# A change to a kernel

A Trainium2 kernel in Tile for eight cores. Each change is traced through the code before it is run; then its result is given, and at the end why.

## The inputs

From the reference program:

~~~python
D_MODEL = 1024
BATCH = 1
SEQ = 512
DEPTH = 1
ATTN_GROUPS = ((128, 1), (512, 4), (2048, 16))
N_ATTN_GROUPS = len(ATTN_GROUPS)
HEADS_PER_GROUP = 6
ATTN_HEADS = N_ATTN_GROUPS * HEADS_PER_GROUP
HEAD_DIM = 64
ATTN_WIDTH = ATTN_HEADS * HEAD_DIM
ATTN_OUT_WIDTH = HEADS_PER_GROUP * HEAD_DIM
REL_BUCKETS = 32
REL_MAX_DISTANCE = 2048
POOL_WINDOWS = (2, 4, 8, 16)
POOL_WIDTH = D_MODEL
POOL_GROUP = POOL_WIDTH // len(POOL_WINDOWS)
SSD_INNER = D_MODEL
SSD_HEAD_DIM = 64
SSD_HEADS = SSD_INNER // SSD_HEAD_DIM
SSD_GROUPS = 2
SSD_STATE = 128
SSD_CONV = 4
SSD_CHUNK = 128
SSD_XBC = SSD_INNER + 2 * SSD_GROUPS * SSD_STATE
D_FF = 2816
FFN_CONV = 3
N_BRANCH = 3
NORM_EPS = 1e-6
IN_SPLIT_SIZES = (ATTN_WIDTH, ATTN_WIDTH, ATTN_WIDTH, POOL_WIDTH, SSD_INNER, SSD_XBC, SSD_HEADS, N_BRANCH * D_MODEL)
IN_WIDTH = sum(IN_SPLIT_SIZES)
kernel_name = "hybrid_gated_dilattn_pool_ssd_trunk"
~~~

The reference program's inputs, by name, type and shape, before any split over the cores:

~~~text
x: bfloat16 [1, 512, 1024]
rel_bias: bfloat16 [32, 18]
ln1_g: bfloat16 [1, 1024]
w_in: bfloat16 [1, 1024, 10128]
b_gate: bfloat16 [1, 3072]
w_a: bfloat16 [1, 384, 1024]
pool_w: bfloat16 [1, 4, 256, 256]
pool_scale: bfloat16 [1, 1024]
w_b: bfloat16 [1, 1024, 1024]
ssd_conv_w: bfloat16 [1, 4, 1536]
ssd_conv_b: bfloat16 [1, 1536]
ssd_dt_bias: bfloat16 [1, 16]
ssd_a_log: bfloat16 [1, 16]
ssd_d: bfloat16 [1, 16]
ssd_norm_w: bfloat16 [1, 1024]
w_c: bfloat16 [1, 1024, 1024]
w_o: bfloat16 [1, 1024, 1024]
ln2_g: bfloat16 [1, 1024]
ffn_w_up: bfloat16 [1, 1024, 5632]
ffn_conv_w: bfloat16 [1, 3, 5632]
ffn_conv_b: bfloat16 [1, 5632]
ffn_w_down: bfloat16 [1, 2816, 1024]
final_g: bfloat16 [1024]
~~~

## The kernel

This version passes the check below. Parts that the changes do not touch are left out, as marked.

~~~python
import math
from contextlib import ExitStack
import numpy as np
import ml_dtypes
import concourse.bass as bass
from concourse import mybir
BF = mybir.dt.bfloat16
F32 = mybir.dt.float32
ALU = mybir.AluOpType
ACT = mybir.ActivationFunctionType
AX = mybir.AxisListType
GROUPS = [list(range(8))]
EPS = 1e-6
NEG = -1.0e30
BUCKETS = 32
MAXDIST = 2048
KT = 8
TOK = 512
OWN = 64
def input_shard_spec():
    eight = ("core_a", "core_b", "hbm")
    return {
        "b_gate": (None, eight),
        "ssd_dt_bias": (None, eight),
        "ssd_a_log": (None, eight),
        "ssd_d": (None, eight),
        "ffn_w_down": (None, eight, None),
    }
def _bucket(dist):
    half = BUCKETS // 2
    nf = np.maximum(dist, 1).astype(np.float32)
    large = half + (np.log(nf / np.float32(half)) / np.float32(math.log(MAXDIST / half))
                    * np.float32(BUCKETS - half)).astype(np.int32)
    return np.where(dist < half, dist, np.minimum(large, BUCKETS - 1))
# ... lines 35 to 37 left out
    for res in range(4):
# ... lines 39 to 48 left out
def _pool_bands():
    out = np.zeros((4, 128, 272), np.float32)
    k = np.arange(128)[:, None]
    t = np.arange(128)[None, :]
    for gi, w in enumerate((2, 4, 8, 16)):
        inside = ((t - k) >= 0) & ((t - k) < w)
        out[gi, :, 0:128] = inside / np.minimum(t + 1, w) - (t == k)
        out[gi, :, 128:256] = inside / w - (t == k)
        far = t[:, :16] + 128 - k
        out[gi, :, 256:272] = ((far >= 0) & (far < w)) / w
    return out.astype(ml_dtypes.bfloat16)
def kernel(tc, ins, outs):
    nc = tc.nc
    pid = nc.partition_id()
    hh = pid // 4
    res = pid % 4
    ds = bass.ds
    def mm(out, lhsT, rhs, start=True, stop=True):
        nc.tensor.matmul(out, lhsT, rhs, start=start, stop=stop)
# ... lines 68 to 70 left out
    scr = nc.dram_tensor("bias_rows", [6 * 1536], BF)
    ET = mybir.EngineType
    with ExitStack() as outer:
        outer.enter_context(tc.manual_schedule(engines={ET.PE, ET.Activation, ET.SP}))
        sb = outer.enter_context(tc.sbuf_pool(name="sb", bufs=1))
        psp = outer.enter_context(tc.psum_pool(name="ps", bufs=8))
        ctx = ExitStack()
        cur = [sb]
        def T(shape, dt, name):
            return cur[0].tile(shape, dt, name=name)
        def PS(shape=(128, 512), dt=F32, name="ps"):
            return psp.tile(list(shape), dt, name=name, tag="ps")
        pw = T([128, 4, 2, 256], BF, "pw")
        wb = T([128, KT, 1024], BF, "wb")
        wc = T([128, KT, 1024], BF, "wc")
        wa = T([96, 4, 1024], BF, "wa")
        wo = T([128, KT, 1024], BF, "wo")
        snd_p = T([128, 8, OWN], BF, "snd_p")
        snd_s = T([128, 8, OWN], BF, "snd_s")
        snd_a = T([96, 2, 8, 16], BF, "snd_a")
        snd_g = T([128, 8, 3, OWN], BF, "snd_g")
        ident = T([128, 128], BF, "ident")
        ones = T([128, 128], BF, "ones")
        mhalf = T([128, 4], F32, "mhalf")
        epsc = T([128, 1], F32, "epsc")
        pv = T([128, 64], F32, "pv")
        frow = T([8, 352], BF, "frow")
        xown = T([64, 1024], BF, "xown")
        rp = T([128, 8, OWN], BF, "rp")
        rs = T([128, 8, OWN], BF, "rs")
        ra = T([96, 8, 2, 16], BF, "ra")
        rg = T([128, 8, 3, OWN], BF, "rg")
        warm = T([128, 4], F32, "warm")
        p1 = ctx.enter_context(tc.sbuf_pool(name="p1", bufs=1))
        cur[0] = p1
        def table(func):
            nc.scalar.activation(warm[:, 1:2], warm[:, 0:1], func)
        def exchange(dst, src, pattern):
            with tc.collective(replica_groups=GROUPS, shared_outs=[dst[:]], sems=1) as cc:
                inc = cc.remote_dma_broadcast_einops(dst[:], src[:], remote_sem=cc.sems[0], rearrange=pattern)
                cc.wait_inc(cc.sems[0], inc, acquire=[dst[:]])
        def share(dst, src, pattern):
            with tc.collective(replica_groups=GROUPS, shared_outs=[d for d in dst], sems=len(dst)) as cc:
                incs = [cc.remote_dma_broadcast_einops(d, o, remote_sem=cc.sems[n], repeat=pattern)
                        for n, (d, o) in enumerate(zip(dst, src))]
                for n, d in enumerate(dst):
                    cc.wait_inc(cc.sems[n], incs[n], acquire=[d])
        SYNC = mybir.DependencyInfo(mybir.DependencyClass.Sync, mybir.DependencyReason.DATA)
        paced = []
        def load(out, in_, depth=2):
            d = nc.sync.dma_start(out=out, in_=in_)
            if len(paced) >= depth:
                tc.add_manual_dep(d.ins, paced[-depth].ins.name, SYNC, reason="paced loads")
            paced.append(d)
            return d
        xin = T([128, 4, 1024], BF, "xin")
        rows1 = T([8, 128], BF, "rows1")
        tab = T([33, 18], BF, "tab")
        nc.scalar.dma_start(out=rows1[:], in_=ins["ln1_g"][0].rearrange("(k p) -> k p", p=128))
        for t in range(4):
            nc.sync.dma_start(out=xin[:, t, :], in_=ins["x"][0, t * 128:(t + 1) * 128, :])
        W = ins["w_in"][0].rearrange("(k p) c -> p k c", p=128)
        wtri = T([128, KT, 384], BF, "wtri")
# ... lines 134 to 139 left out
        frows = PTall[0:6].rearrange("p a b c -> p (a b c)")[:, 0:1536].rearrange("p (m b) -> p m b", b=6)
# ... lines 141 to 152 left out
        load(pw[:], ins["pool_w"][0].rearrange("g (k p) d -> p g k d", p=128))
        for dst, name in ((wb, "w_b"), (wc, "w_c")):
            src = ins[name][0].rearrange("(k p) d -> p k d", p=128)
            for k in range(0, KT, 2):
                load(dst[:, k:k + 2, :], src[:, k:k + 2, :])
        A = ins["w_a"][0]
        load(wa[:, 0:2, :], A[0:192, :].rearrange("(q p) d -> p q d", p=96))
        load(wa[:, 2, :], A[256:352, :])
        load(wa[0:32, 3, :], A[352:384, :], 3)
        load(wa[32:96, 3, :], A[192:256, :], 4)
        anti8 = T([128, 128], BF, "anti8")
        tri = T([128, 128], BF, "tri")
        tgt = T([128, 128], BF, "tgt")
        negm = T([128, 4, 128], BF, "negm")
        nc.vector.memset(warm[:], 1.0)
        nc.vector.memset(epsc[:], EPS)
        nc.vector.memset(ident[:], 0.0)
        nc.vector.memset(anti8[:], 0.0)
        nc.vector.memset(tri[:], 1.0)
        nc.vector.memset(tgt[:], 1.0)
        nc.vector.memset(negm[:], 0.0)
        nc.vector.memset(ones[:], 1.0)
        nc.vector.memset(mhalf[:], -0.5)
        nc.vector.memset(tab[32:33, :], NEG)
        table(ACT.Sqrt)
        nc.gpsimd.affine_select(out=ident[:], in_=ident[:], compare_op=ALU.not_equal, fill=1.0, base=0,
                                pattern=[[-1, 128]], channel_multiplier=1)
        rows = T([16, 128], BF, "rows")
        rows2 = T([35, 128], BF, "rows2")
        head2 = T([128, 3, 2], BF, "head2")
        bands = T([128, 272], BF, "bands")
        nc.gpsimd.dma_start(out=rows[0:4, :], in_=ins["ssd_conv_w"][0][:, ds(pid * 128, 128)])
        nc.gpsimd.dma_start(out=rows[4:8, :], in_=ins["ssd_conv_w"][0][:, ds(hh * 128 + 1024, 128)])
        nc.gpsimd.dma_start(out=rows[8:12, :], in_=ins["ssd_conv_w"][0][:, ds(hh * 128 + 1280, 128)])
        nc.gpsimd.dma_start(out=rows[12:13, :], in_=ins["ssd_conv_b"][:, ds(pid * 128, 128)])
        nc.gpsimd.dma_start(out=rows[13:14, :], in_=ins["ssd_conv_b"][:, ds(hh * 128 + 1024, 128)])
        nc.gpsimd.dma_start(out=rows[14:15, :], in_=ins["ssd_conv_b"][:, ds(hh * 128 + 1280, 128)])
        nc.gpsimd.dma_start(out=head2[:, 0, :], in_=ins["ssd_dt_bias"][0].partition_broadcast(128))
        nc.gpsimd.dma_start(out=bands[:], in_=bands_d[ds(pid // 2, 1), :, :].rearrange("o p c -> (o p) c"))
        nc.gpsimd.affine_select(out=tgt[:], in_=tgt[:], compare_op=ALU.is_gt, fill=0.0, base=0,
# ... lines 193 to 205 left out
        M = T([128, 2, 512], BF, "M")
# ... lines 207 to 217 left out
        with tc.manual_schedule(engines={ET.DVE}):
            def square(t):
                if t % 2 == 0:
                    nc.vector.scalar_tensor_tensor(sgs_all[:].rearrange("p a b -> p (a b)"), xin[:, t, :], 1.0, xin[:, t, :],
                                                   op0=ALU.mult, op1=ALU.mult, accum_out=ss[:, t:t + 1])
                else:
                    nc.scalar.activation(M[:].rearrange("p a b -> p (a b)"), xin[:, t, :], ACT.Square, accum_out=ss[:, t:t + 1])
            def root(t):
                nc.scalar.activation(rstd[:, t:t + 1], ss[:, t:t + 1], ACT.Sqrt, bias=epsc[:], scale=1.0 / 1024)
                nc.vector.reciprocal(rstd[:, t:t + 1], rstd[:, t:t + 1])
                nc.vector.tensor_scalar(dgs[t][:], ident[:], rstd[:, t:t + 1], None, op0=ALU.mult)
            def flip(t):
                for half in range(2):
                    up = PS(name="ups")
                    for k in range(4):
                        kk = half * 4 + k
                        mm(up[:, k * 128:(k + 1) * 128], xin[:, t, kk * 128:(kk + 1) * 128], dgs[t][:])
                    dst = uT[:, half * 4:half * 4 + 4, t * 128:(t + 1) * 128]
                    if half == 0 or t == 3:
                        nc.vector.tensor_tensor(dst, up[:].rearrange("p (k j) -> p k j", k=4),
                                                G1[:, 4 * half:4 * half + 4].unsqueeze(2).to_broadcast([128, 4, 128]), op=ALU.mult)
                    else:
                        for k in range(4):
                            nc.scalar.activation(dst[:, k], up[:, k * 128:(k + 1) * 128], ACT.Copy, scale=G1[:, 4 + k:5 + k])
            square(0)
            root(0)
            square(1)
            root(1)
            square(2)
            square(3)
            root(2)
            root(3)
            for t in range(4):
                flip(t)
        pin = T([128, 4, 128], BF, "pin")
        dtr = T([128, 4, 2], F32, "dtr")
        for t in range(4):
            pp = PS()
            for k in range(KT):
                mm(pp[:, 0:130], uT[:, k, t * 128:(t + 1) * 128], wpd[:, k, :], start=k == 0, stop=k == KT - 1)
            nc.vector.tensor_copy(pin[:, t, :], pp[:, 0:128])
            nc.vector.tensor_tensor(dtr[:, t, :], pp[:, 128:130], head2[:, 0, :], op=ALU.add)
        dt = T([128, 4, 2], F32, "dt")
        nc.scalar.activation(dt[:], dtr[:], ACT.Softplus)
        uTr = T([128, KT, 128], BF, "uTr")
        uv = uT.rearrange("p k (j r) -> p k j r", r=4)
        pv_ps = PS([128, 1024], BF)
        nc.tensor.transpose(pv_ps[:, 0:15], rows[0:15, :], ident[0:15, 0:15])
        nc.vector.tensor_copy(pv[:, 0:15], pv_ps[:, 0:15])
        cdiag = T([128, 12, 128], BF, "cdiag")
        for i in range(12):
            nc.vector.tensor_scalar(cdiag[:, i, :], ident[:], pv[:, i:i + 1], None, op0=ALU.mult)
        for c in range(3):
            bp = PS()
            if c < 2:
                mm(bp[0:6, :], tab[:, 0:6], onehot[:, c * 512:c * 512 + 512])
            else:
                for g in (1, 2):
                    mm(bp[0:6, (g - 1) * 256:g * 256], tab[:, 6 * g:6 * g + 6], onehot[:, (3 + g) * 256:(4 + g) * 256])
            put = nc.scalar.copy if c == 0 else nc.vector.tensor_copy
            put(frows[:, :, 2 * c:2 * c + 2].rearrange("p m b -> p b m"), bp[0:6, :].rearrange("p (b m) -> p b m", b=2))
        nc.scalar.dma_start(out=scr[:].rearrange("(a b) -> a b", b=1536), in_=frows.rearrange("p m b -> p (m b)"))
        for n, name in enumerate(("pool_scale", "ssd_norm_w", "ln2_g", "final_g")):
            src = ins[name] if name == "final_g" else ins[name][0]
            nc.gpsimd.dma_start(out=rows2[n * 8:n * 8 + 8, :], in_=src.rearrange("(k p) -> k p", p=128))
        for s in range(2):
            nc.gpsimd.dma_start(out=frow[s * 4:s * 4 + 3, :], in_=ins["ffn_conv_w"][0][:, ds(pid * 352 + s * 2816, 352)])
            nc.gpsimd.dma_start(out=frow[s * 4 + 3:s * 4 + 4, :], in_=ins["ffn_conv_b"][:, ds(pid * 352 + s * 2816, 352)])
        nc.gpsimd.dma_start(out=xown[:], in_=ins["x"][0, ds(pid * 64, 64), :])
        snd_q = T([128, 2, 4, 2, 128], BF, "snd_q")
        rq = T([128, 8, 2, 128], BF, "rq")
        ebs, Ls = [], []
        def decay(h):
            bc = PS()
            for c in range(4):
                mm(bc[:, c * 128:(c + 1) * 128], abf[:, c, h:h + 1].to_broadcast([128, 128]), tri[:])
            sg = PS()
            mm(sg[:], ident[:], negm[:].rearrange("p c l -> p (c l)"), start=True, stop=False)
            for c in range(4):
                mm(sg[:, c * 128:(c + 1) * 128], abf[:, c, h:h + 1].to_broadcast([128, 128]), tri[:], start=False, stop=c == 3)
            eb = T([128, 512], BF, f"eb{h}")
            nc.scalar.activation(eb[:], bc[:], ACT.Exp)
            sgs = sgs_all[:, h, :].rearrange("p (c l) -> p c l", c=4)
            nc.vector.tensor_tensor(sgs, sg[:].rearrange("p (c l) -> p c l", c=4),
                                    acs[:, :, h].unsqueeze(2).to_broadcast([128, 4, 128]), op=ALU.subtract)
            L = T([128, 512], BF, f"L{h}")
            nc.scalar.activation(L[:], sgs_all[:, h, :], ACT.Exp)
            ebs.append(eb)
            Ls.append(L)
        def tri_proj(b, dsts):
            qp = PS()
            for k in range(KT):
                mm(qp[:], wtri[:, k, b * 128:(b + 1) * 128], uT[:, k, :], start=k == 0, stop=k == KT - 1)
            for n, (h, at) in enumerate(dsts):
                put = nc.scalar.copy if (b + n) % 2 else nc.vector.tensor_copy
                put(snd_q[:, h, :, at, :], qp[:].rearrange("p (j r) -> p r j", r=4))
        tri_proj(0, ((0, 0),))
        d32 = T([128, 1], F32, "d32")
        nc.vector.tensor_copy(d32[:], head2[:, 2, 0:1])
        A2 = T([128, 2], F32, "A2")
        nc.scalar.activation(A2[:], head2[:, 1, :], ACT.Exp)
        nc.vector.tensor_scalar(A2[:], A2[:], -1.0, None, op0=ALU.mult)
        abf = T([128, 4, 2], BF, "abf")
        nc.vector.tensor_tensor(abf[:], dt[:], A2[:].unsqueeze(1).to_broadcast([128, 4, 2]), op=ALU.mult)
        aflat = abf[:].rearrange("p c h -> p (c h)")
        tri_proj(1, ((0, 1), (1, 1)))
        tp = PS()
        mm(tp[:, 0:8], tgt[:], aflat)
        mm(tp[:, 8:16], ones[:], aflat)
        mm(tp[:, 16:24], tri[:], aflat)
        dec = T([128, 2, 4, 2], F32, "dec")
        nc.scalar.activation(dec[:].rearrange("p a c h -> p (a c h)"), tp[:, 0:16], ACT.Exp)
        acs = T([128, 4, 2], F32, "acs")
        nc.vector.tensor_copy(acs[:].rearrange("p c h -> p (c h)"), tp[:, 16:24])
        decay(0)
        tri_proj(2, ((1, 0),))
        decay(1)
        exchange(rq, snd_q[:].rearrange("p h r b j -> p (h r) b j"), "R p S b j -> S p R b j")
        table(ACT.Silu)
        nc.scalar.copy(uTr[:].unsqueeze(3), uv[:, :, :, ds(res, 1)])
        pre = T([128, 515], BF, "pre")
        preg = T([128, 2, 131], BF, "preg")
        bcs = T([128, 2, 128], BF, "bcs")
        bca = T([128, 8, 2, 128], BF, "bca")
        BC = T([128, 2, 512], BF, "BC")
        xs = T([128, 512], BF, "xs")
        zs = T([128, 512], BF, "zs")
        nc.vector.memset(pre[:, 0:3], 0.0)
        bcp = PS()
        for b in range(2):
            for k in range(KT):
                mm(bcp[:, b * 131:(b + 1) * 131], wssd[:, k, 128 + b * 128:256 + b * 128], uTp[:, k, ds(res * 128, 131)],
                   start=k == 0, stop=k == KT - 1)
        nc.vector.tensor_copy(preg[:].rearrange("p b j -> p (b j)"), bcp[:, 0:262])
# ... lines 352 to 354 left out
        nc.vector.tensor_copy(pre[:, 3:515], sp[:])
        gp = PS()
        for b in range(2):
            for j in range(4):
                mm(gp[:, b * 128:(b + 1) * 128], cdiag[:, 4 + b * 4 + j, :], preg[:, b, j:j + 128], start=j == 0, stop=j == 3)
            nc.scalar.activation(bcs[:, b, :], gp[:, b * 128:(b + 1) * 128], ACT.Silu, bias=pv[:, 13 + b:14 + b])
        share([bca[:]], [bcs[:]], "R p b j -> S p R b j")
        nc.vector.tensor_copy(BC[:].rearrange("p b (r j) -> p r b j", r=4), bca[:, ds(hh * 4, 4)])
        dps = PS()
        for m in range(4):
            mm(dps[:, m * 128:(m + 1) * 128], pin[:, m, :], bands[:, 0:128] if m == 0 else bands[:, 128:256],
               start=True, stop=m == 0)
            if m:
                mm(dps[:, m * 128:m * 128 + 16], pin[:, m - 1, :], bands[:, 256:272], start=False, stop=True)
        nc.vector.tensor_copy(snd_p[:].rearrange("p a b -> p (a b)"), dps[:])
        cp = PS()
        for j in range(4):
            mm(cp[:], cdiag[:, j, :], pre[:, j:j + 512], start=j == 0, stop=j == 3)
        nc.scalar.activation(xs[:], cp[:], ACT.Silu, bias=pv[:, 12:13])
        V2 = T([128, 192], BF, "V2")
        vt = T([128, 2, 192], BF, "vt")
        vp = PS()
        for k in range(KT):
            mm(vp[:, 0:192], uTr[:, k, :], wv2[:, k, 0:192], start=k == 0, stop=k == KT - 1)
        nc.vector.tensor_copy(V2[:, 0:128], vp[:, ds(hh * 64, 128)])
        nc.vector.tensor_copy(V2[:, 128:192], vp[:, ds(hh * -128 + 128, 64)])
        vtp = PS([128, 1024], BF)
        for n in range(4):
            nc.tensor.transpose(vtp[:, n * 128:(n + 1) * 128], rq[:, 6 + n // 2, n % 2, :], ident[:])
        vtv = vtp[:, 0:512].rearrange("p (v b j) -> p v b j", v=2, b=2)
        nc.vector.tensor_copy(vt[:, :, 0:128], vtv[:, :, 0, :])
        nc.vector.tensor_copy(vt[:, :, 128:192], vtv[:, :, 1, ds(hh * 64, 64)])
        kall = T([128, 8, 256], BF, "kall")
        vall = T([128, 8, 192], BF, "vall")
        share([kall[:], vall[:]], [rq[:, 3].rearrange("p b j -> p (b j)"), vt[:, 0, :]], "R p f -> S p R f")
        qm = T([128, 3, 128], BF, "qm")
        nc.vector.tensor_scalar(qm[:], rq[:, 0:3, 1, :], side[:], None, op0=ALU.mult)
        exchange(rp, snd_p, "R p S j -> S p R j")
        xT, BT, CT = xs[:], BC[:, 0, :], BC[:, 1, :]
        zp = PS()
        for k in range(KT):
            mm(zp[:], wssd[:, k, 384:512], uT[:, k, :], start=k == 0, stop=k == KT - 1)
        nc.scalar.activation(zs[:], zp[:], ACT.Silu)
        pv2_ps = PS([128, 1024], BF)
        nc.tensor.transpose(pv2_ps[:, 0:35], rows2[:], ident[0:35, 0:35])
        nc.vector.tensor_copy(pv[:, 15:50], pv2_ps[:, 0:35])
        PSC, NW, G2, GF, BG = (pv[:, 15:23], pv[:, 23:31], pv[:, 31:39], pv[:, 39:47], pv[:, 47:50])
        bgh = T([128, 3], F32, "bgh")
        nc.vector.tensor_scalar(bgh[:], BG, 0.5, None, op0=ALU.mult)
        xtp = PS([128, 1024], BF)
        for c in range(4):
            nc.tensor.transpose(xtp[:, c * 128:(c + 1) * 128], xT[:, c * 128:(c + 1) * 128], ident[:])
        for c in range(3):
            nc.tensor.transpose(xtp[:, 512 + c * 128:512 + (c + 1) * 128], BT[:, c * 128:(c + 1) * 128], ident[:])
        cbp = PS()
        for c in range(4):
# ... lines 411 to 419 left out
        CE = T([128, 2, 512], BF, "CE")
# ... lines 421 to 427 left out
        nc.scalar.dma_start(out=bias[:, 2], in_=bass.AP(v.tensor, v.offset, [[6, 128], [1, 768]]))
        def gate_proj(i):
            gp = PS()
            for k in range(KT):
                mm(gp[:], wgt[:, k, i * 128:(i + 1) * 128], uT[:, k, :], start=k == 0, stop=k == KT - 1)
            th = T([128, 512], BF, f"th{i}")
            nc.scalar.activation(th[:], gp[:], ACT.Tanh, bias=bgh[:, i:i + 1], scale=0.5)
            nc.vector.tensor_scalar(snd_g[:, :, i, :], th[:].rearrange("p (s j) -> p s j", s=8), 0.5, 0.5,
                                    op0=ALU.mult, op1=ALU.add)
        table(ACT.Exp)
        gate_proj(0)
        stp = PS()
        for c in range(3):
            mm(stp[:, c * 128:(c + 1) * 128], Btok[:, c, :], xcd[:, c].rearrange("p h q -> p (h q)"))
        prevf = T([128, 2, 2, 64], F32, "prevf")
        prev = T([128, 3, 2, 64], BF, "prev")
        stv = stp[:, 0:384].rearrange("p (c h q) -> p c h q", c=3, h=2)
        nc.vector.tensor_copy(prev[:, 0], stv[:, 0])
        for c in (1, 2):
            for h in range(2):
                oldh = prevf[:, 0, h] if c == 2 else prev[:, 0, h]
                nc.vector.scalar_tensor_tensor(prevf[:, c - 1, h], oldh, dec[:, 1, c, h:h + 1], stv[:, c, h],
                                               op0=ALU.mult, op1=ALU.add)
            nc.scalar.copy(prev[:, c], prevf[:, c - 1])
        k0s = T([128, 4, 256], BF, "k0s")
        v0s = T([128, 4, 192], BF, "v0s")
        nc.vector.tensor_copy(k0s[:], kall[:, ds(hh * 4, 4), :])
        nc.vector.tensor_copy(v0s[:], vall[:, ds(hh * 4, 4), :])
        def qblk(g, i):
            return rq[64 * i:64 * i + 64, g, 0, :] if i < 2 else qm[:, g, :]
        def kblk(g, i):
            return rq[64 * i:64 * i + 64, 3 + g, 0, :] if i < 2 else rq[:, 3 + g, 1, :]
        rl = T([128, 3], F32, "rl")
        sc = []
        def scores(i):
            s0 = PS()
            mm(s0[:], anti8[:], bias[:, i, :, 0:4].rearrange("p m b -> p b m"), start=True, stop=False)
            k0 = k0s[64 * i:64 * i + 64, :, 0:128] if i < 2 else k0s[:, :, 128:256]
            mm(s0[:], qblk(0, i), k0, start=False, stop=True)
            s1 = PS()
            for g in (1, 2):
                o = s1[:, (g - 1) * 128:g * 128]
                mm(o, anti8[:], bias[:, i, :, 3 + g], start=True, stop=False)
                mm(o, qblk(g, i), kblk(g, i), start=False, stop=True)
            mx = T([128, 4], F32, f"mx{i}")
            nc.vector.reduce_max(mx[:, 0:1], s0[:], axis=AX.X)
            nc.vector.reduce_max(mx[:, 1:2], s1[:, 0:256], axis=AX.X)
            nc.vector.tensor_scalar(mx[:, 2:3], mx[:, 0:1], mx[:, 1:2], -0.125, op0=ALU.max, op1=ALU.mult)
            sc.append((s0, s1, mx))
        def expo(i):
            s0, s1, mx = sc[i]
            P = Pall[:, i]
            l2 = T([128, 2], F32, f"l2{i}")
            nc.scalar.activation(P[:, 0:4].rearrange("p a b -> p (a b)"), s0[:], ACT.Exp, bias=mx[:, 2:3], scale=0.125,
                                 accum_out=l2[:, 0:1])
            nc.scalar.activation(P[:, 4:6].rearrange("p a b -> p (a b)"), s1[:, 0:256], ACT.Exp, bias=mx[:, 2:3],
                                 scale=0.125, accum_out=l2[:, 1:2])
            nc.vector.tensor_tensor(rl[:, i:i + 1], l2[:, 0:1], l2[:, 1:2], op=ALU.add)
            nc.vector.reciprocal(rl[:, i:i + 1], rl[:, i:i + 1])
        def p_transpose(i):
            ptp = PS([128, 1024], BF)
            for b in range(6):
                nc.tensor.transpose(ptp[:, b * 128:(b + 1) * 128], Pall[:, i, b, :], ident[:])
            PT = PTall[:, i]
            nc.vector.tensor_copy(PT.rearrange("p a b -> p (a b)"), ptp[:, 0:768])
            return PT
        def pv_mm(i, PT):
            for b in range(6):
                if b < 4:
                    rhs = v0s[:, b, 64 * i:64 * i + 64]
                else:
                    rhs = vt[:, 1, 64 * i:64 * i + 64] if b == 4 else V2[:, 64 * i:64 * i + 64]
                mm(ops[:, i * 64:(i + 1) * 64], PT[:, b, :], rhs, start=b == 0, stop=b == 5)
        gate_proj(1)
        scores(0)
        expo(0)
        scores(1)
        expo(1)
        yp = PS()
        for h in range(2):
            for c in range(4):
                s = slice(c * 128, (c + 1) * 128)
                o = yp[64 * h:64 * h + 64, s]
                mm(o, xc[:, c, h, :], M[:, h, s], start=True, stop=c == 0)
                if c:
                    mm(o, prev[:, c - 1, h, :], CE[:, h, s], start=False, stop=True)
        yf = T([128, 512], F32, "yf")
        nc.vector.scalar_tensor_tensor(yf[:], xT, d32[:], yp[:], op0=ALU.mult, op1=ALU.add)
        done_s = nc.vector.tensor_tensor(snd_s[:].rearrange("p a b -> p (a b)"), yf[:], zs[:], op=ALU.mult)
        exchange(rs, snd_s, "R p S j -> S p R j")
        scores(2)
        expo(2)
        gate_proj(2)
        exchange(rg, snd_g, "R p S i j -> S p R i j")
        PT0 = p_transpose(0)
        PT1 = p_transpose(1)
        ops = PS()
        pv_mm(0, PT0)
        PT2 = p_transpose(2)
        pv_mm(1, PT1)
        pv_mm(2, PT2)
        On = T([128, 3, 64], BF, "On")
        nc.vector.tensor_tensor(On[:], ops[:, 0:192].rearrange("p (i q) -> p i q", i=3),
                                rl[:].unsqueeze(2).to_broadcast([128, 3, 64]), op=ALU.mult)
        otp = PS([128, 1024], BF)
        onf = On[:].rearrange("p i q -> p (i q)")
        for a in range(2):
            nc.tensor.transpose(otp[0:96, a * 128:(a + 1) * 128], onf[:, a * 96:(a + 1) * 96], ident[:])
        done_a = nc.vector.tensor_copy(snd_a[:].rearrange("p a s j -> p (a s j)"), otp[0:96, 0:256])
        exchange(ra, snd_a, "R p a S j -> S p R a j")
        ctx.close()
        cur[0] = outer.enter_context(tc.sbuf_pool(name="p2", bufs=1, reuse_waits="tile"))
        wup = T([128, KT, 704], BF, "wup")
        wdn = T([128, 3, 1024], BF, "wdn")
        wu = ins["ffn_w_up"][0].rearrange("(k p) c -> p k c", p=128)
        paced.append(done_s)
        src = ins["w_o"][0].rearrange("(k p) d -> p k d", p=128)
        for k in (0, 2, 4, 6):
            load(wo[:, k:k + 2, :], src[:, k:k + 2, :], 1 if k < 4 else 2)
        for s in range(2):
            load(wup[:, :, s * 352:(s + 1) * 352], wu[:, :, ds(pid * 352 + s * 2816, 352)])
        def heat(n):
            hp = PS()
            for _ in range(n):
                mm(hp[:], ones[:], wb[:, 0, 0:512])
        qp = PS()
        for g in range(4):
            for m in range(2):
                for k in range(2):
                    o = (g * 2 + m) * 64
                    mm(qp[:, o:o + 64], pw[:, g, k, m * 128:(m + 1) * 128], rp[:, g * 2 + k, :], start=k == 0, stop=k == 1)
        qT = T([128, KT, OWN], BF, "qT")
        def bc8(v):
            return v.unsqueeze(2).to_broadcast([128, KT, OWN])
        def p8(ps):
            return ps[:].rearrange("p (k j) -> p k j", k=KT)
        nc.vector.tensor_tensor(qT[:], p8(qp), bc8(PSC), op=ALU.mult)
        sq = T([128, KT, OWN], BF, "sq")
        nc.scalar.activation(sq[:], rs[:], ACT.Square)
        ysw = T([128, KT, OWN], BF, "ysw")
        nc.vector.tensor_tensor(ysw[:], rs[:], bc8(NW), op=ALU.mult)
        nps = PS()
        for g in range(2):
            for k in range(4):
                mm(nps[:, g * 64:(g + 1) * 64], ones[:], sq[:, g * 4 + k, :], start=k == 0, stop=k == 3)
        ybp = PS()
        for m in range(8):
            for k in range(KT):
                mm(ybp[:, m * 64:(m + 1) * 64], wb[:, k, m * 128:(m + 1) * 128], qT[:, k, :], start=k == 0, stop=k == KT - 1)
        nrm = T([128, 2, OWN], F32, "nrm")
        nc.scalar.activation(nrm[:].rearrange("p g j -> p (g j)"), nps[:, 0:128], ACT.Sqrt, bias=epsc[:], scale=1.0 / 512)
        nc.vector.reciprocal(nrm[:], nrm[:])
        ysn = T([128, 2, 4, OWN], BF, "ysn")
        nc.vector.tensor_tensor(ysn[:], ysw[:].rearrange("p (g k) j -> p g k j", g=2),
                                nrm[:].unsqueeze(2).to_broadcast([128, 2, 4, OWN]), op=ALU.mult)
        ycp = PS()
        for m in range(8):
# ... lines 585 to 588 left out
        for k in range(KT):
            nc.tensor.transpose(xop[:, k * 64:(k + 1) * 64], xown[:, k * 128:(k + 1) * 128], ident[0:64, 0:64])
        xoT = T([128, KT, OWN], BF, "xoT")
        nc.scalar.copy(xoT[:].rearrange("p k j -> p (k j)"), xop[:, 0:512])
        gate = rg[:].rearrange("p r i j -> p (r i) j")
        t1 = T([128, KT, OWN], F32, "t1")
        t2 = T([128, KT, OWN], F32, "t2")
        nc.vector.tensor_tensor(t1[:], p8(ybp), gate[:, 8:16, :], op=ALU.mult)
        nc.vector.tensor_tensor(t2[:], p8(ycp), gate[:, 16:24, :], op=ALU.mult)
        nc.vector.tensor_tensor(t1[:], t1[:], t2[:], op=ALU.add)
        def p4(ps):
            return ps[:, 0:256].rearrange("p (k j) -> p k j", k=4)
        HALF = (slice(0, 4), slice(4, 8))
        wop = [PS(), PS()]
        for a in range(2):
            mm(wop[a][:, 0:256], ident[:], xoT[:, HALF[a]].rearrange("p k j -> p (k j)"), start=True, stop=False)
        heat(4)
        t0 = T([128, KT, OWN], F32, "t0")
        mg = T([128, KT, OWN], BF, "mg")
# ... lines 608 to 618 left out
        for kh in range(2):
            for a in range(2):
                for m in range(4):
                    for k in range(4 * kh, 4 * kh + 4):
                        mm(wop[a][:, m * 64:(m + 1) * 64], wo[:, k, (4 * a + m) * 128:(4 * a + m + 1) * 128], mg[:, k, :],
                           start=False, stop=k == KT - 1 and m == 3)
        n1p = PS()
        for a in range(2):
            nc.scalar.activation(sq1[:, HALF[a]], p4(wop[a]), ACT.Square)
            nc.vector.tensor_tensor(x1g[:, HALF[a]], p4(wop[a]), G2[:, HALF[a]].unsqueeze(2).to_broadcast([128, 4, OWN]), op=ALU.mult)
            for k in range(4 * a, 4 * a + 4):
                mm(n1p[:, 0:64], ones[:], sq1[:, k, :], start=k == 0, stop=k == KT - 1)
        nr1 = T([128, OWN], F32, "nr1")
        nc.scalar.activation(nr1[:], n1p[:, 0:64], ACT.Sqrt, bias=epsc[:], scale=1.0 / 1024)
        table(ACT.Silu)
        nc.vector.reciprocal(nr1[:], nr1[:])
        u2 = [T([128, 4, OWN], BF, f"u2{a}") for a in range(2)]
        u2a = [T([128, 8, 4, OWN], BF, f"u2a{a}") for a in range(2)]
        for a in range(2):
            last_u2 = nc.vector.tensor_tensor(u2[a][:], x1g[:, HALF[a]], nr1[:].unsqueeze(1).to_broadcast([128, 4, OWN]), op=ALU.mult)
        with tc.collective(replica_groups=GROUPS, shared_outs=[t[:] for t in u2a], sems=2) as cc:
            incs = [cc.remote_dma_broadcast_einops(u2a[a][:], u2[a][:], remote_sem=cc.sems[a], repeat="R p k j -> S p R k j")
                    for a in range(2)]
            for a in range(2):
                cc.wait_inc(cc.sems[a], incs[a], acquire=[u2a[a][:]])
        for a in range(2):
            nc.scalar.copy(x1[:, HALF[a]], p4(wop[a]))
        paced.append(last_u2)
        load(wdn[:, 0:2, :], ins["ffn_w_down"][0][0:256, :].rearrange("(k p) d -> p k d", p=128), 1)
        load(wdn[0:96, 2, :], ins["ffn_w_down"][0][256:352, :], 1)
        fv_ps = PS([128, 1024], BF)
        WID = (128, 128, 96)
        for i in range(3):
            nc.tensor.transpose(fv_ps[0:WID[i], i * 8:(i + 1) * 8], frow[:, i * 128:i * 128 + WID[i]], ident[0:8, 0:8])
        fv = T([128, 3, 8], F32, "fv")
        nc.vector.memset(fv[:], 0.0)
# ... lines 655 to 659 left out
        def up_mm(i, s, a):
            wd = WID[i]
            if a == 0:
                ups[i, s] = PS()
            for k in range(4):
                kk = 4 * a + k
                mm(ups[i, s][0:wd, :], wup[:, kk, s * 352 + i * 128:s * 352 + i * 128 + wd], u2a[a][:, :, k, :],
                   start=kk == 0, stop=kk == KT - 1)
        def ffn_conv(i, s):
            wd = WID[i]
            up = ups[i, s]
            w = lambda j: fv[0:wd, i, s * 4 + j:s * 4 + j + 1]
            H = T([128, 514], BF, f"H{i}{s}")
            nc.vector.memset(H[:, 0:2], 0.0)
            nc.scalar.copy(H[0:wd, 2:514], up[0:wd, :])
            cv = T([128, 512], F32, f"cv{i}{s}")
            nc.scalar.activation(cv[0:wd], up[0:wd, :], ACT.Identity, bias=w(3), scale=w(2))
            nc.vector.scalar_tensor_tensor(cv[0:wd], H[0:wd, 0:512], w(0), cv[0:wd], op0=ALU.mult, op1=ALU.add)
            nc.vector.scalar_tensor_tensor(cv[0:wd], H[0:wd, 1:513], w(1), cv[0:wd], op0=ALU.mult, op1=ALU.add)
            return cv
        def glu(i, ca, cv):
            wd = WID[i]
            sl = T([128, 512], BF, f"sl{i}")
            nc.scalar.activation(sl[0:wd], ca[0:wd], ACT.Silu)
            nc.vector.tensor_tensor(hT[0:wd, i, :], sl[0:wd], cv[0:wd], op=ALU.mult)
# ... lines 685 to 709 left out
        def down(m, i):
            wd = WID[i]
            mm(dps[m][:], wdn[0:wd, i, m * 128:(m + 1) * 128], hT[0:wd, i, :], start=i == 0, stop=i == 2)
# ... lines 713 to 729 left out
        def gather(n):
            rd = PS()
            for c in range(8):
                mm(rd[:, 0:128], ident[:], rcv[n][:, c].rearrange("p d j -> p (d j)"), start=c == 0, stop=c == 7)
            sl2 = slice(2 * n, 2 * n + 2)
            nc.vector.tensor_tensor(x2[:, sl2], rd[:, 0:128].rearrange("p (d j) -> p d j", d=2), x1[:, sl2], op=ALU.add)
            nc.scalar.activation(sq2[:, sl2], x2[:, sl2], ACT.Square)
            nc.vector.tensor_tensor(zf[:, sl2], x2[:, sl2], GF[:, sl2].unsqueeze(2).to_broadcast([128, 2, OWN]), op=ALU.mult)
# ... lines 738 to 752 left out
        def roots():
            for side in range(2):
                p = slice(64 * side, 64 * side + 64)
                nc.scalar.activation(r2[p], s2p[side][p, 0:1], ACT.Sqrt, bias=epsc[p], scale=1.0 / 1024)
            nc.vector.reciprocal(r2[:], r2[:])
# ... lines 758 to 762 left out
        with tc.collective(replica_groups=GROUPS, shared_outs=[t[:] for t in rcv] + [d for d, _ in pieces], sems=9) as cc:
            incs = [cc.remote_dma_broadcast_einops(rcv[n][:], part[n][:], remote_sem=cc.sems[n],
                                                   rearrange="R p d S j -> S p R d j") for n in range(4)]
            for n in range(4):
                cc.wait_inc(cc.sems[n], incs[n], acquire=[rcv[n][:]])
            gather(0)
            gather(1)
# ... lines 770 to 779 left out
            for n in (0, 1, 2, 4, 3):
                cc.wait_inc(cc.sems[4 + n], incs[n], acquire=[pieces[n][0]])
        y = T([128, 8, 512], BF, "y")
        ov = outs[0][0].rearrange("(c p) (h d) -> h p c d", p=64, h=2)
# ... lines 784 to 792 left out
~~~

## The check

Each version is built for the chip and then run in the instruction-level simulator with its race detector on. The run must end, and the outputs must be finite and agree with the reference within bounds. A version can fail by a data race, a semaphore race, a deadlock, NaN or inf, wrong values, a read of memory that it has not written, or a refusal by the build. The simulator fills memory that was never written with NaN and refuses most reads of bytes that still belong to an earlier tile. Tile gives a tile its slot at its first write; tiles of one tag take their slots in the order in which the code first writes them, while other ready work may be reordered; a deadlock over slots is found when the kernel is built. The race detector takes semaphore waits and drains, with what follows from them, as order. Queue order serves between TensorE's matmuls and transposes, except in the row-tile case below; on another engine it does not order a compute instruction's write after an earlier compute instruction's read, whatever the distance. It also counts as data races, when nothing orders them, two engines on one PSUM bank and 32-partition quadrant, reads included; two matmuls from different row tiles of one tiling mode into one bank and quadrant; and two Pool instructions in which different Q7 cores both read or both write the same 16 partitions, the cores being counted from each operand's start partition. A wait on an engine's compute instruction covers its earlier compute instructions. Most reads of SBUF or PSUM bytes last written under another tensor's name are refused, padding included.

## Change 1, to the kernel above

~~~diff
--- before.py
+++ after.py
@@ -101,6 +101,8 @@
         ra = T([96, 8, 2, 16], BF, "ra")
         rg = T([128, 8, 3, OWN], BF, "rg")
         warm = T([128, 4], F32, "warm")
+        yb = T([128, KT, OWN], F32, "yb")
+        blank = T([128, 512], BF, "blank")
         p1 = ctx.enter_context(tc.sbuf_pool(name="p1", bufs=1))
         cur[0] = p1
         def table(func):
@@ -115,6 +117,10 @@
                         for n, (d, o) in enumerate(zip(dst, src))]
                 for n, d in enumerate(dst):
                     cc.wait_inc(cc.sems[n], incs[n], acquire=[d])
+        def heat(n):
+            hp = PS()
+            for _ in range(n):
+                mm(hp[:], ones[:], blank[:])
         SYNC = mybir.DependencyInfo(mybir.DependencyClass.Sync, mybir.DependencyReason.DATA)
         paced = []
         def load(out, in_, depth=2):
@@ -167,11 +173,12 @@
         nc.vector.memset(warm[:], 1.0)
         nc.vector.memset(epsc[:], EPS)
         nc.vector.memset(ident[:], 0.0)
+        nc.vector.memset(blank[:], 0.0)
+        nc.vector.memset(ones[:], 1.0)
         nc.vector.memset(anti8[:], 0.0)
         nc.vector.memset(tri[:], 1.0)
         nc.vector.memset(tgt[:], 1.0)
         nc.vector.memset(negm[:], 0.0)
-        nc.vector.memset(ones[:], 1.0)
         nc.vector.memset(mhalf[:], -0.5)
         nc.vector.memset(tab[32:33, :], NEG)
         table(ACT.Sqrt)
@@ -239,16 +246,19 @@
                     else:
                         for k in range(4):
                             nc.scalar.activation(dst[:, k], up[:, k * 128:(k + 1) * 128], ACT.Copy, scale=G1[:, 4 + k:5 + k])
+            heat(7)
             square(0)
             root(0)
             square(1)
+            square(2)
             root(1)
-            square(2)
             square(3)
             root(2)
             root(3)
             for t in range(4):
                 flip(t)
+                if t < 2:
+                    heat(2)
         pin = T([128, 4, 128], BF, "pin")
         dtr = T([128, 4, 2], F32, "dtr")
         for t in range(4):
@@ -264,9 +274,6 @@
         pv_ps = PS([128, 1024], BF)
         nc.tensor.transpose(pv_ps[:, 0:15], rows[0:15, :], ident[0:15, 0:15])
         nc.vector.tensor_copy(pv[:, 0:15], pv_ps[:, 0:15])
-        cdiag = T([128, 12, 128], BF, "cdiag")
-        for i in range(12):
-            nc.vector.tensor_scalar(cdiag[:, i, :], ident[:], pv[:, i:i + 1], None, op0=ALU.mult)
         for c in range(3):
             bp = PS()
             if c < 2:
@@ -276,7 +283,10 @@
                     mm(bp[0:6, (g - 1) * 256:g * 256], tab[:, 6 * g:6 * g + 6], onehot[:, (3 + g) * 256:(4 + g) * 256])
             put = nc.scalar.copy if c == 0 else nc.vector.tensor_copy
             put(frows[:, :, 2 * c:2 * c + 2].rearrange("p m b -> p b m"), bp[0:6, :].rearrange("p (b m) -> p b m", b=2))
-        nc.scalar.dma_start(out=scr[:].rearrange("(a b) -> a b", b=1536), in_=frows.rearrange("p m b -> p (m b)"))
+        cdiag = T([128, 12, 128], BF, "cdiag")
+        for i in range(12):
+            nc.vector.tensor_scalar(cdiag[:, i, :], ident[:], pv[:, i:i + 1], None, op0=ALU.mult)
+        nc.gpsimd.dma_start(out=scr[:].rearrange("(a b) -> a b", b=1536), in_=frows.rearrange("p m b -> p (m b)"))
         for n, name in enumerate(("pool_scale", "ssd_norm_w", "ln2_g", "final_g")):
             src = ins[name] if name == "final_g" else ins[name][0]
             nc.gpsimd.dma_start(out=rows2[n * 8:n * 8 + 8, :], in_=src.rearrange("(k p) -> k p", p=128))
@@ -286,6 +296,9 @@
         nc.gpsimd.dma_start(out=xown[:], in_=ins["x"][0, ds(pid * 64, 64), :])
         snd_q = T([128, 2, 4, 2, 128], BF, "snd_q")
         rq = T([128, 8, 2, 128], BF, "rq")
+        bca = T([128, 8, 2, 128], BF, "bca")
+        kall = T([128, 8, 256], BF, "kall")
+        vall = T([128, 8, 192], BF, "vall")
         ebs, Ls = [], []
         def decay(h):
             bc = PS()
@@ -304,6 +317,7 @@
             nc.scalar.activation(L[:], sgs_all[:, h, :], ACT.Exp)
             ebs.append(eb)
             Ls.append(L)
+        nc.scalar.copy(uTr[:].unsqueeze(3), uv[:, :, :, ds(res, 1)])
         def tri_proj(b, dsts):
             qp = PS()
             for k in range(KT):
@@ -332,13 +346,22 @@
         decay(0)
         tri_proj(2, ((1, 0),))
         decay(1)
-        exchange(rq, snd_q[:].rearrange("p h r b j -> p (h r) b j"), "R p S b j -> S p R b j")
+        outer.enter_context(tc.manual_schedule(engines={ET.Pool}))
+        legs = outer.enter_context(ExitStack())
+        cc = legs.enter_context(tc.collective(replica_groups=GROUPS, sems=8, shared_outs=[
+            t[:] for t in (rq, bca, kall, vall, rp, rs, rg, ra)]))
+        sent = {}
+        def send(n, dst, src, **pattern):
+            sent[n] = (cc.remote_dma_broadcast_einops(dst, src, remote_sem=cc.sems[n], **pattern), dst)
+        def take(n):
+            cc.wait_inc(cc.sems[n], sent[n][0], acquire=[sent[n][1]])
+        send(0, rq[:], snd_q[:].rearrange("p h r b j -> p (h r) b j"), rearrange="R p S b j -> S p R b j")
+        take(0)
+        send(2, kall[:], rq[:, 3].rearrange("p b j -> p (b j)"), repeat="R p f -> S p R f")
         table(ACT.Silu)
-        nc.scalar.copy(uTr[:].unsqueeze(3), uv[:, :, :, ds(res, 1)])
         pre = T([128, 515], BF, "pre")
         preg = T([128, 2, 131], BF, "preg")
         bcs = T([128, 2, 128], BF, "bcs")
-        bca = T([128, 8, 2, 128], BF, "bca")
         BC = T([128, 2, 512], BF, "BC")
         xs = T([128, 512], BF, "xs")
         zs = T([128, 512], BF, "zs")
@@ -358,8 +381,7 @@
             for j in range(4):
                 mm(gp[:, b * 128:(b + 1) * 128], cdiag[:, 4 + b * 4 + j, :], preg[:, b, j:j + 128], start=j == 0, stop=j == 3)
             nc.scalar.activation(bcs[:, b, :], gp[:, b * 128:(b + 1) * 128], ACT.Silu, bias=pv[:, 13 + b:14 + b])
-        share([bca[:]], [bcs[:]], "R p b j -> S p R b j")
-        nc.vector.tensor_copy(BC[:].rearrange("p b (r j) -> p r b j", r=4), bca[:, ds(hh * 4, 4)])
+        send(1, bca[:], bcs[:], repeat="R p b j -> S p R b j")
         dps = PS()
         for m in range(4):
             mm(dps[:, m * 128:(m + 1) * 128], pin[:, m, :], bands[:, 0:128] if m == 0 else bands[:, 128:256],
@@ -367,6 +389,7 @@
             if m:
                 mm(dps[:, m * 128:m * 128 + 16], pin[:, m - 1, :], bands[:, 256:272], start=False, stop=True)
         nc.vector.tensor_copy(snd_p[:].rearrange("p a b -> p (a b)"), dps[:])
+        send(4, rp[:], snd_p[:], rearrange="R p S j -> S p R j")
         cp = PS()
         for j in range(4):
             mm(cp[:], cdiag[:, j, :], pre[:, j:j + 512], start=j == 0, stop=j == 3)
@@ -384,12 +407,14 @@
         vtv = vtp[:, 0:512].rearrange("p (v b j) -> p v b j", v=2, b=2)
         nc.vector.tensor_copy(vt[:, :, 0:128], vtv[:, :, 0, :])
         nc.vector.tensor_copy(vt[:, :, 128:192], vtv[:, :, 1, ds(hh * 64, 64)])
-        kall = T([128, 8, 256], BF, "kall")
-        vall = T([128, 8, 192], BF, "vall")
-        share([kall[:], vall[:]], [rq[:, 3].rearrange("p b j -> p (b j)"), vt[:, 0, :]], "R p f -> S p R f")
+        send(3, vall[:], vt[:, 0, :], repeat="R p f -> S p R f")
+        take(1)
+        nc.vector.tensor_copy(BC[:].rearrange("p b (r j) -> p r b j", r=4), bca[:, ds(hh * 4, 4)])
+        take(2)
+        take(3)
+        take(4)
         qm = T([128, 3, 128], BF, "qm")
         nc.vector.tensor_scalar(qm[:], rq[:, 0:3, 1, :], side[:], None, op0=ALU.mult)
-        exchange(rp, snd_p, "R p S j -> S p R j")
         xT, BT, CT = xs[:], BC[:, 0, :], BC[:, 1, :]
         zp = PS()
         for k in range(KT):
@@ -448,7 +473,7 @@
                 oldh = prevf[:, 0, h] if c == 2 else prev[:, 0, h]
                 nc.vector.scalar_tensor_tensor(prevf[:, c - 1, h], oldh, dec[:, 1, c, h:h + 1], stv[:, c, h],
                                                op0=ALU.mult, op1=ALU.add)
-            nc.scalar.copy(prev[:, c], prevf[:, c - 1])
+            nc.vector.tensor_copy(prev[:, c], prevf[:, c - 1])
         k0s = T([128, 4, 256], BF, "k0s")
         v0s = T([128, 4, 192], BF, "v0s")
         nc.vector.tensor_copy(k0s[:], kall[:, ds(hh * 4, 4), :])
@@ -498,11 +523,11 @@
                 else:
                     rhs = vt[:, 1, 64 * i:64 * i + 64] if b == 4 else V2[:, 64 * i:64 * i + 64]
                 mm(ops[:, i * 64:(i + 1) * 64], PT[:, b, :], rhs, start=b == 0, stop=b == 5)
-        gate_proj(1)
         scores(0)
         expo(0)
         scores(1)
         expo(1)
+        gate_proj(1)
         yp = PS()
         for h in range(2):
             for c in range(4):
@@ -514,42 +539,9 @@
         yf = T([128, 512], F32, "yf")
         nc.vector.scalar_tensor_tensor(yf[:], xT, d32[:], yp[:], op0=ALU.mult, op1=ALU.add)
         done_s = nc.vector.tensor_tensor(snd_s[:].rearrange("p a b -> p (a b)"), yf[:], zs[:], op=ALU.mult)
-        exchange(rs, snd_s, "R p S j -> S p R j")
+        send(5, rs[:], snd_s[:], rearrange="R p S j -> S p R j")
         scores(2)
         expo(2)
-        gate_proj(2)
-        exchange(rg, snd_g, "R p S i j -> S p R i j")
-        PT0 = p_transpose(0)
-        PT1 = p_transpose(1)
-        ops = PS()
-        pv_mm(0, PT0)
-        PT2 = p_transpose(2)
-        pv_mm(1, PT1)
-        pv_mm(2, PT2)
-        On = T([128, 3, 64], BF, "On")
-        nc.vector.tensor_tensor(On[:], ops[:, 0:192].rearrange("p (i q) -> p i q", i=3),
-                                rl[:].unsqueeze(2).to_broadcast([128, 3, 64]), op=ALU.mult)
-        otp = PS([128, 1024], BF)
-        onf = On[:].rearrange("p i q -> p (i q)")
-        for a in range(2):
-            nc.tensor.transpose(otp[0:96, a * 128:(a + 1) * 128], onf[:, a * 96:(a + 1) * 96], ident[:])
-        done_a = nc.vector.tensor_copy(snd_a[:].rearrange("p a s j -> p (a s j)"), otp[0:96, 0:256])
-        exchange(ra, snd_a, "R p a S j -> S p R a j")
-        ctx.close()
-        cur[0] = outer.enter_context(tc.sbuf_pool(name="p2", bufs=1, reuse_waits="tile"))
-        wup = T([128, KT, 704], BF, "wup")
-        wdn = T([128, 3, 1024], BF, "wdn")
-        wu = ins["ffn_w_up"][0].rearrange("(k p) c -> p k c", p=128)
-        paced.append(done_s)
-        src = ins["w_o"][0].rearrange("(k p) d -> p k d", p=128)
-        for k in (0, 2, 4, 6):
-            load(wo[:, k:k + 2, :], src[:, k:k + 2, :], 1 if k < 4 else 2)
-        for s in range(2):
-            load(wup[:, :, s * 352:(s + 1) * 352], wu[:, :, ds(pid * 352 + s * 2816, 352)])
-        def heat(n):
-            hp = PS()
-            for _ in range(n):
-                mm(hp[:], ones[:], wb[:, 0, 0:512])
         qp = PS()
         for g in range(4):
             for m in range(2):
@@ -562,6 +554,45 @@
         def p8(ps):
             return ps[:].rearrange("p (k j) -> p k j", k=KT)
         nc.vector.tensor_tensor(qT[:], p8(qp), bc8(PSC), op=ALU.mult)
+        ybp = PS()
+        for m in range(8):
+            for k in range(KT):
+                mm(ybp[:, m * 64:(m + 1) * 64], wb[:, k, m * 128:(m + 1) * 128], qT[:, k, :], start=k == 0, stop=k == KT - 1)
+        nc.scalar.copy(yb[:].rearrange("p k j -> p (k j)"), ybp[:])
+        PT0 = p_transpose(0)
+        PT1 = p_transpose(1)
+        ops = PS()
+        pv_mm(0, PT0)
+        gate_proj(2)
+        send(6, rg[:], snd_g[:], rearrange="R p S i j -> S p R i j")
+        PT2 = p_transpose(2)
+        pv_mm(1, PT1)
+        pv_mm(2, PT2)
+        On = T([128, 3, 64], BF, "On")
+        nc.vector.tensor_tensor(On[:], ops[:, 0:192].rearrange("p (i q) -> p i q", i=3),
+                                rl[:].unsqueeze(2).to_broadcast([128, 3, 64]), op=ALU.mult)
+        otp = PS([128, 1024], BF)
+        onf = On[:].rearrange("p i q -> p (i q)")
+        for a in range(2):
+            nc.tensor.transpose(otp[0:96, a * 128:(a + 1) * 128], onf[:, a * 96:(a + 1) * 96], ident[:])
+        done_a = nc.vector.tensor_copy(snd_a[:].rearrange("p a s j -> p (a s j)"), otp[0:96, 0:256])
+        send(7, ra[:], snd_a[:], rearrange="R p a S j -> S p R a j")
+        take(5)
+        take(6)
+        take(7)
+        legs.close()
+        ctx.close()
+        cur[0] = outer.enter_context(tc.sbuf_pool(name="p2", bufs=1, reuse_waits="tile"))
+        wup = T([128, KT, 704], BF, "wup")
+        wdn = T([128, 3, 1024], BF, "wdn")
+        wu = ins["ffn_w_up"][0].rearrange("(k p) c -> p k c", p=128)
+        paced.append(done_s)
+        src = ins["w_o"][0].rearrange("(k p) d -> p k d", p=128)
+        for k in (0, 2, 4, 6):
+            load(wo[:, k:k + 2, :], src[:, k:k + 2, :], 1 if k < 4 else 2)
+        for s in range(2):
+            load(wup[:, :, s * 352:(s + 1) * 352], wu[:, :, ds(pid * 352 + s * 2816, 352)])
+        table(ACT.Sqrt)
         sq = T([128, KT, OWN], BF, "sq")
         nc.scalar.activation(sq[:], rs[:], ACT.Square)
         ysw = T([128, KT, OWN], BF, "ysw")
@@ -570,10 +601,6 @@
         for g in range(2):
             for k in range(4):
                 mm(nps[:, g * 64:(g + 1) * 64], ones[:], sq[:, g * 4 + k, :], start=k == 0, stop=k == 3)
-        ybp = PS()
-        for m in range(8):
-            for k in range(KT):
-                mm(ybp[:, m * 64:(m + 1) * 64], wb[:, k, m * 128:(m + 1) * 128], qT[:, k, :], start=k == 0, stop=k == KT - 1)
         nrm = T([128, 2, OWN], F32, "nrm")
         nc.scalar.activation(nrm[:].rearrange("p g j -> p (g j)"), nps[:, 0:128], ACT.Sqrt, bias=epsc[:], scale=1.0 / 512)
         nc.vector.reciprocal(nrm[:], nrm[:])
@@ -593,7 +620,7 @@
         gate = rg[:].rearrange("p r i j -> p (r i) j")
         t1 = T([128, KT, OWN], F32, "t1")
         t2 = T([128, KT, OWN], F32, "t2")
-        nc.vector.tensor_tensor(t1[:], p8(ybp), gate[:, 8:16, :], op=ALU.mult)
+        nc.vector.tensor_tensor(t1[:], yb[:], gate[:, 8:16, :], op=ALU.mult)
         nc.vector.tensor_tensor(t2[:], p8(ycp), gate[:, 16:24, :], op=ALU.mult)
         nc.vector.tensor_tensor(t1[:], t1[:], t2[:], op=ALU.add)
         def p4(ps):
~~~

### Trace

1. Hunks in order:
- `yb` (F32, 2048 B) and `blank` (BF16, 1024 B) join `sb`.
- `heat` moves up and reads `ones` and `blank` instead of `ones` and `wb`.
- Memsets: `blank` is new, `ones` is earlier.
- The DVE section gains `heat(7)` and two `heat(2)` calls; `square(2)` now comes before `root(1)`.
- The `cdiag` block drops below the `bp` loop; the `scr` store moves from the scalar queue to the gpsimd queue.
- `bca`, `kall`, `vall` are declared earlier; the `uTr` copy is earlier.
- Pool becomes manual. One collective with 8 semaphores replaces the separate `exchange`/`share` calls up to `ra`; sends and takes are spread out.
- The `prev` copy goes to DVE; `gate_proj(1)` and `gate_proj(2)` move.
- `qp`, `qT`, `ybp` move before `ctx.close()`, with `yb` holding the product; `t1` reads `yb`; `table(ACT.Sqrt)` is added.

2. Space. `sb` before: weights pw 4096 + wb, wc, wo 49152 + wa 8192 = 61440; send buffers 5632; receive buffers 5632; the small ones (ident, ones, mhalf, epsc, pv, frow, xown, warm) 256+256+16+4+256+704+2048+16 = 3556. That is 76260 B, and 79332 B after the change. The usable partition is about 208 KiB, leaving about 130 KiB to `p1`. The printed p1 tiles plus natural sizes for the omitted ones come to at least roughly 105 KiB, and `p1` grows only by `qT`, 1024 B. The omitted shapes stop an exact sum, but a margin likely remains.

3. `heat`. Does it read written bytes? `nc.vector.memset(blank[:], 0.0)` and `nc.vector.memset(ones[:], 1.0)` precede the first call, each under its own name. Shapes: lhsT [128,128], rhs [128,512], output 512 fp32 = 2048 B, one bank. Each matmul has start and stop true, so it overwrites. Nobody reads `hp`; its slot is released after its last matmul, and the next owner's TensorE writes follow in order. All heat matmuls use K=128, so no two row tiles of one mode are involved.

4. DVE/ACT order in the manual section. DVE: square(0), reciprocal 0, dgs 0, square(2), reciprocal 1, dgs 1, reciprocals and dgs 2 and 3. ACT: sqrt 0, square(1), sqrt 1, square(3), sqrt 2, sqrt 3. Could a circular wait form? `square(2)` needs only `xin` and the earlier write of `sgs_all`. sqrt 2 needs `ss[:,2:3]`, written before reciprocal 1 on DVE, and reciprocal 1 needs sqrt 1, which stands earlier on ACT. All edges run forward in code order. PE: heat(7), flip(0) with two `ups`, heat(2), flip(1), heat(2), flip(2), flip(3); every `ups` reader is in the same flip, so 8 slots suffice.

5. `cdiag` and `scr`. The first `cdiag` reader printed is the `gp` loop after `preg`, so twelve writes below the `bp` loop still come first. The store goes BF16 to BF16, SBUF to DRAM, legal on gpsimd. Did the old pair of DMAs lean on the scalar queue? By the Trainium skill's DMA page, two DMAs on one queue are not ordered in completion, so queue identity could not supply this order; the read-back of `scr` needs a tracked semaphore wait either way. Some lines building `v` are left out. The printed read goes through `v.tensor`, so the tensor stays visible to dependency tracking.

6. The Pool store waits for `frows`, whose writers are ACT and DVE copies of `bp`. `bp` needs `tab` and `onehot`. Part of the onehot building is left out; nothing printed makes it depend on a later Pool instruction.

7. `uTr`. `uv[:, :, :, ds(res, 1)]` views `uT`, completed by flip(3). The copy is now before `tri_proj(0)`, still ahead of its reader `vp`. Its tile has its own slot.

8. The single collective. `shared_outs` holds eight tiles: four declared just above in `p1`, four in `sb`. Semaphores 0 to 7 are each used by one `send`. Can one wait be met by another leg's increments? `sent[n]` pairs `cc.sems[n]` with its own increment, and each `take(n)` occurs once, for n = 0 to 7. No sharing. Both functions are called before the kernel-level `as cc` is rebound at the `u2a` collective, and the `cc` inside `exchange` and `share` is local.

9. Sources before sends: send(0) `snd_q` after tri_proj 0, 1, 2; send(2) reads `rq[:, 3]`, after `take(0)` acquired `rq`; send(1) `bcs` after both SiLUs; send(4) `snd_p` after the `dps` copy; send(3) `vt[:, 0, :]` after the two `vt` copies; send(5) `snd_s`; send(6) `snd_g` after gates 0, 1 and 2; send(7) `snd_a`. Each patterned shape is unchanged; the kall source is [128,256] to [128,8,256], the vall source [128,192] to [128,8,192].

10. Readers after takes: `BC` follows take(1); `k0s` and `v0s` follow takes 2 and 3; `qp` reads `rp` after take(4); `sq` and `ysw` read `rs` after take(5); `gate` reads `rg` after take(6); `ra` is acquired by take(7). `vtp` and `qm` read `rq` after take(0). The removed exchange waits therefore all have a counterpart.

11. Can the Pool order deadlock across cores? The order is send 0, take 0, send 2, send 1, send 4, send 3, takes 1, 2, 3, 4, send 5, send 6, send 7, takes 5, 6, 7. For take(1) to be reached, `vt` must be ready. It needs `vtp`, which sits on PE after `gp`, `dps`, `cp`, `vp`; none of them reads `bca`, `kall`, `vall` or `rp`. send(5) needs `yp`, whose inputs need takes 1 to 4, already passed. Every core runs the same list, so no core holds a send that a peer's earlier take requires.

12. PSUM slots in the moved part. scores(0) and scores(1) take four, `gate_proj(1)` one, `yp` one, scores(2) two: eight, with the first ones freed by expo(0) on ACT before any further need. Then `qp`, `ybp`, two `ptp`, `ops`, `gp`, `ptp`, `otp`. Only `ops` stays open across others, over `gp` and PT2: nine first writes never precede an owed reader. `ybp` is now freed early by `nc.scalar.copy(yb...)`, less pressure than before.

13. Is qT's scaling ready? `PSC` is `pv[:, 15:23]`, copied from `pv2_ps` after the `rows2` loads, before `qp` in code. `pw` and `wb` are loaded through `load` near the top. `bc8` and `p8` are defined in the moved block and used afterwards. `qT` in `p1` has its last reader, `ybp`, before `ctx.close()`. `yb` lives in `sb`, so `t1`'s read after the close sees live bytes; shape [128,8,64] matches the gate slice.

14. Closing order: take 7, `legs.close()`, `ctx.close()`, then `p2` with `reuse_waits="tile"`. Sources and destinations in `p1` are tracked tiles. Incoming remote data for `kall`, `vall`, `bca`, `rq` has been waited for before p2 reuses those bytes. `prev` moved to DVE is an F32 to BF16 SBUF copy, legal there. Pool stays manual for the final collective; printed code there sends before waiting. Some lines are left out.

15. Weighing: no certain fault appears. The riskiest new access is send(2), a DMA reading `rq[:, 3]` while the same collective is open; `take(0)` with `acquire=[rq[:]]` on the line before it closes that. Second is the long-lived collective with manual Pool; step 11 finds no cycle. The forecast is a pass, with residual risk of a hang or a race in the builder's handling of the collective.

Verdict before the run: it passes the check (chance of passing: 77 in 100).

### Result

The version passed the check.

## Why change 1 passed

A near version deadlocked:

~~~text
concourse.bass_interp.DeadlockException: Deadlock detected!
Core 0, ins I-898, BassTilePoolBoundary (release boundary of pool p1) from kernel.py::583 deadlocked waiting for instruction I-1007, InstTensorTensor from kernel.py::622 to complete in instruction I-898
Core 0, ins I-898, BassTilePoolBoundary (release boundary of pool p1) from kernel.py::583 deadlocked waiting for instruction I-1621, BassTileRelease from test.py::544 to start in instruction I-898
Core 0, ins I-899, BassTilePoolBoundary (alloc boundary of pool p2) from kernel.py::584 deadlocked waiting for instruction I-898, BassTilePoolBoundary (release boundary of pool p1) from kernel.py::583 to start in instruction I-899
[cut]
~~~

From that version to this one:

~~~diff
--- before.py
+++ after.py
@@ -102,4 +102,5 @@
         rg = T([128, 8, 3, OWN], BF, "rg")
         warm = T([128, 4], F32, "warm")
+        yb = T([128, KT, OWN], F32, "yb")
         blank = T([128, 512], BF, "blank")
         p1 = ctx.enter_context(tc.sbuf_pool(name="p1", bufs=1))
@@ -558,5 +559,4 @@
             for k in range(KT):
                 mm(ybp[:, m * 64:(m + 1) * 64], wb[:, k, m * 128:(m + 1) * 128], qT[:, k, :], start=k == 0, stop=k == KT - 1)
-        yb = T([128, KT, OWN], F32, "yb")
         nc.scalar.copy(yb[:].rearrange("p k j -> p (k j)"), ybp[:])
         PT0 = p_transpose(0)
@@ -581,4 +581,5 @@
         take(6)
         take(7)
+        legs.close()
         ctx.close()
         cur[0] = outer.enter_context(tc.sbuf_pool(name="p2", bufs=1, reuse_waits="tile"))
@@ -663,5 +664,4 @@
         for a in range(2):
             last_u2 = nc.vector.tensor_tensor(u2[a][:], x1g[:, HALF[a]], nr1[:].unsqueeze(1).to_broadcast([128, 4, OWN]), op=ALU.mult)
-        legs.close()
         with tc.collective(replica_groups=GROUPS, shared_outs=[t[:] for t in u2a], sems=2) as cc:
             incs = [cc.remote_dma_broadcast_einops(u2a[a][:], u2[a][:], remote_sem=cc.sems[a], repeat="R p k j -> S p R k j")
~~~

The easiest place to break was the boundary where `p1` closes and `p2` opens. `ybp` is now computed before `ctx.close()`, but its product is read long after, in `nc.vector.tensor_tensor(t1[:], yb[:], gate[:, 8:16, :], op=ALU.mult)`. `yb = T([128, KT, OWN], F32, "yb")` now stands before `cur[0] = p1`, so `yb` belongs to `sb` and `p1` owes it nothing.

In the near version the same line stood after `ybp`, in `p1`. I-898, the release boundary of `p1`, waited for I-1007, an `InstTensorTensor`. Counting the differing lines puts I-1007 on that `t1` statement. `t1` belongs to `p2`, whose alloc boundary I-899 waits for I-898. So the release waits for `t1`, and `t1` needs space that only the release opens. The rule comes from the message: a pool's release boundary waits for the readers of its tiles.

The second difference is `legs.close()`, once placed after the `u2` products. The open collective lists `rq`, `bca`, `kall` and `vall`, all in `p1`. The passing order closes it before `ctx.close()`. I-898 also waited for the release I-1621, whose tile is not named: `yb` or a collective buffer is possible. Moving only one of the two lines was not run.

On a chip. No chip run of this version is shown, and a pass in the simulator leaves that open.

The trace in hindsight. The forecast was right. Step 13 decided it: "`yb` lives in `sb`". Step 14 noted that `legs.close()` precedes `ctx.close()`. Neither named the boundary cycle, and step 15 ranked send(2) as riskiest.
Step 11 is false in "For take(1) to be reached, `vt` must be ready" and "takes 1 to 4, already passed": `cc.wait_inc` executes nothing by default and holds no engine; this core's later accesses to the acquired buffers wait. In the printed code the inputs of `yp` also trace only to take(1), through `BC`; `rp`, of take(4), is first read later, by `qp`.
Steps 5, 6 and 14 rested partly on left-out lines, and step 2 guessed "roughly 105 KiB". The pass settles the doubts over space and the collective under the checker only.

To carry over. When work moves ahead of a pool's close, check that every tile still read afterwards was allocated in a pool that outlives the close. A late reader that itself needs the next pool can turn the release into a cycle.
